# Copying the transposed mLSTM gate rows out of PSUM into `cols`

A Trainium2 kernel in raw Bass, reviewed for correctness before it was run.

## The reference

~~~python
import jax, jax.numpy as jnp
from jax import lax
import numpy as np
D_MODEL = 1024
BATCH = 1
SEQ = 256
DEPTH = 2
DEC_BATCH = 8
DEC_SEQ = 8
PAST_LEN = 256
PAGE_SIZE = 128
N_A_LAYERS = DEPTH // 2
N_B_LAYERS = DEPTH - N_A_LAYERS
A_HEADS = 8
A_DV = D_MODEL // A_HEADS
A_DK = A_DV // 2
A_HK = A_HEADS * A_DK
A_HV = A_HEADS * A_DV
A_PROJ = 2 * A_HK + 2 * A_HV + 2 * A_HEADS
MLSTM_CHUNK = 64
B_HEADS = 8
B_HD = D_MODEL // B_HEADS
B_HW = B_HEADS * B_HD
MOBA_BLOCK = 256
MOBA_TOPK = 3
PROMPT_Q_BLOCK = 16
D_FF = 2816
EPS = 1e-6
kernel_name = "yoco_mlstm_moba_macaron_step"
F32 = jnp.float32
def rmsnorm(x, g):
    xf = x.astype(F32)
    y = xf * lax.rsqrt(jnp.mean(xf * xf, axis=-1, keepdims=True) + EPS)
    return (y * g.astype(F32)).astype(x.dtype)
def swiglu(h, w_in, w_out):
    gu = h @ w_in
    g, u = jnp.split(gu, 2, axis=-1)
    return (jax.nn.silu(g) * u) @ w_out
def alibi_slopes():
    return 2.0 ** (-8.0 * jnp.arange(1, B_HEADS + 1, dtype=F32) / B_HEADS)
def mlstm_cell(q, k, v, logi, logf, c0, n0, m0, chunk):
    bt, t, nh, _ = q.shape
    dv = v.shape[-1]
    nc = t // chunk
    def to_chunks(a):
        return a.astype(F32).reshape(bt, nc, chunk, nh, -1).transpose(1, 0, 3, 2, 4)
    def gate_chunks(a):
        return a.astype(F32).reshape(bt, nc, chunk, nh).transpose(1, 0, 3, 2)
    causal = jnp.tril(jnp.ones((chunk, chunk), dtype=bool))
    def step(carry, inp):
        c, n, m = carry
        qc, kc, vc, li, lf = inp
        b = jnp.cumsum(lf, axis=-1)
        d = jnp.where(causal, b[..., :, None] - b[..., None, :] + li[..., None, :], -jnp.inf)
        inter = b + m[..., None]
        m_loc = jnp.maximum(inter, jnp.max(d, axis=-1))
        w_intra = jnp.exp(d - m_loc[..., None])
        w_inter = jnp.exp(inter - m_loc)
        sw = jnp.einsum('bhtd,bhsd->bhts', qc, kc) * w_intra
        num = w_inter[..., None] * jnp.einsum('bhtd,bhde->bhte', qc, c) + jnp.einsum('bhts,bhse->bhte', sw, vc)
        qn = w_inter * jnp.einsum('bhtd,bhd->bht', qc, n) + jnp.sum(sw, axis=-1)
        den = jnp.maximum(jnp.abs(qn), jnp.exp(-m_loc))
        hc = num / den[..., None]
        b_last = b[..., -1]
        g = b_last[..., None] - b + li
        m_new = jnp.maximum(b_last + m, jnp.max(g, axis=-1))
        a = jnp.exp(b_last + m - m_new)
        w = jnp.exp(g - m_new[..., None])
        c_new = a[..., None, None] * c + jnp.einsum('bhs,bhsd,bhse->bhde', w, kc, vc)
        n_new = a[..., None] * n + jnp.einsum('bhs,bhsd->bhd', w, kc)
        return (c_new, n_new, m_new), hc
    xs = (to_chunks(q), to_chunks(k), to_chunks(v), gate_chunks(logi), gate_chunks(logf))
    (c, n, m), hs = lax.scan(step, (c0.astype(F32), n0.astype(F32), m0.astype(F32)), xs)
    h = hs.transpose(1, 0, 3, 2, 4).reshape(bt, t, nh, dv)
    return h, c, n, m
def mlstm_mixer(h, w_in, b_gate, g_head, w_out, c0, n0, m0, chunk):
    bt, t, _ = h.shape
    proj = h @ w_in
    q, k, v, o, gates = jnp.split(proj, [A_HK, 2 * A_HK, 2 * A_HK + A_HV, 2 * A_HK + 2 * A_HV], axis=-1)
    q = q.reshape(bt, t, A_HEADS, A_DK)
    k = k.reshape(bt, t, A_HEADS, A_DK) * (A_DK ** -0.5)
    v = v.reshape(bt, t, A_HEADS, A_DV)
    gates = gates.astype(F32) + b_gate.astype(F32)
    logi = gates[..., :A_HEADS]
    logf = jax.nn.log_sigmoid(gates[..., A_HEADS:])
    hc, c, n, m = mlstm_cell(q, k, v, logi, logf, c0, n0, m0, chunk)
    hn = hc * lax.rsqrt(jnp.mean(hc * hc, axis=-1, keepdims=True) + EPS)
    hn = hn.reshape(bt, t, A_HV) * g_head.astype(F32)
    out = (jax.nn.sigmoid(o.astype(F32)) * hn).astype(h.dtype) @ w_out
    return out, c, n, m
def moba_attention(q, k, v, q_pos, q_block):
    bt, tq, nh, hd = q.shape
    tk = k.shape[1]
    nb = -(-tk // MOBA_BLOCK)
    pad = nb * MOBA_BLOCK - tk
    kb = jnp.pad(k, ((0, 0), (0, pad), (0, 0), (0, 0))).reshape(bt, nb, MOBA_BLOCK, nh, hd)
    vb = jnp.pad(v, ((0, 0), (0, pad), (0, 0), (0, 0))).reshape(bt, nb, MOBA_BLOCK, nh, hd)
    k_mean = jnp.mean(kb.astype(F32), axis=2)
    n_sel = min(MOBA_TOPK, nb)
    slopes = alibi_slopes()
    scale = hd ** -0.5
    b_idx = jnp.arange(bt)[:, None, None, None]
    h_idx = jnp.arange(nh)[None, None, :, None]
    blk_off = jnp.arange(MOBA_BLOCK, dtype=jnp.int32)
    nq = tq // q_block
    qs = q.reshape(bt, nq, q_block, nh, hd).transpose(1, 0, 2, 3, 4)
    ps = q_pos.reshape(nq, q_block)
    def attend(args):
        qc, pc = args
        own = pc // MOBA_BLOCK
        qf = qc.astype(F32)
        gate = jnp.einsum('bqhd,bnhd->bqhn', qf, k_mean)
        past = jnp.arange(nb)[None, :] < own[:, None]
        gate = jnp.where(past[None, :, None, :], gate, -jnp.inf)
        top_val, top_idx = lax.top_k(gate, n_sel)
        own_b = jnp.broadcast_to(own[None, :, None, None], (bt, q_block, nh, 1)).astype(top_idx.dtype)
        idx = jnp.concatenate([top_idx, own_b], axis=-1)
        ok = jnp.concatenate([jnp.isfinite(top_val), jnp.ones((bt, q_block, nh, 1), dtype=bool)], axis=-1)
        kg = kb[b_idx, idx, :, h_idx]
        vg = vb[b_idx, idx, :, h_idx]
        key_pos = idx[..., None] * MOBA_BLOCK + blk_off
        dist = pc[None, :, None, None, None] - key_pos
        s = jnp.einsum('bqhd,bqhnkd->bqhnk', qf, kg.astype(F32)) * scale
        s = s - slopes[None, None, :, None, None] * dist.astype(F32)
        s = jnp.where(ok[..., None] & (dist >= 0), s, -jnp.inf)
        p = jax.nn.softmax(s.reshape(bt, q_block, nh, -1), axis=-1).reshape(s.shape)
        out = jnp.einsum('bqhnk,bqhnkd->bqhd', p, vg.astype(F32))
        return out.astype(q.dtype)
    out = lax.map(attend, (qs, ps))
    return out.transpose(1, 0, 2, 3, 4).reshape(bt, tq, nh, hd)
def trunk(x, c_in, n_in, m_in, k_past, v_past, q_pos, chunk, q_block,
          g_norm, w_ffn_in, w_ffn_out, w_in_a, b_gate_a, g_head_a, w_out_a,
          g_kv, w_kv, w_q_b, w_out_b, g_final):
    bt, t, _ = x.shape
    cs, ns, ms = [], [], []
    k_new = v_new = k_all = v_all = None
    for l in range(DEPTH):
        x = x + 0.5 * swiglu(rmsnorm(x, g_norm[l, 0]), w_ffn_in[l, 0], w_ffn_out[l, 0])
        h = rmsnorm(x, g_norm[l, 1])
        if l < N_A_LAYERS:
            out, c, n, m = mlstm_mixer(h, w_in_a[l], b_gate_a[l], g_head_a[l], w_out_a[l],
                                       c_in[l], n_in[l], m_in[l], chunk)
            cs.append(c); ns.append(n); ms.append(m)
        else:
            j = l - N_A_LAYERS
            q = (h @ w_q_b[j]).reshape(bt, t, B_HEADS, B_HD)
            att = moba_attention(q, k_all, v_all, q_pos, q_block)
            out = att.reshape(bt, t, B_HW) @ w_out_b[j]
        x = x + out
        x = x + 0.5 * swiglu(rmsnorm(x, g_norm[l, 2]), w_ffn_in[l, 1], w_ffn_out[l, 1])
        if l == N_A_LAYERS - 1:
            kv = rmsnorm(x, g_kv) @ w_kv
            k_new, v_new = jnp.split(kv, 2, axis=-1)
            k_new = k_new.reshape(bt, t, B_HEADS, B_HD)
            v_new = v_new.reshape(bt, t, B_HEADS, B_HD)
            if k_past is None:
                k_all, v_all = k_new, v_new
            else:
                k_all = jnp.concatenate([k_past.astype(k_new.dtype), k_new], axis=1)
                v_all = jnp.concatenate([v_past.astype(v_new.dtype), v_new], axis=1)
    y = rmsnorm(x, g_final)
    return y, jnp.stack(cs), jnp.stack(ns), jnp.stack(ms), k_new, v_new
def setup_inputs(seed: int = 0) -> dict:
    key = jax.random.key(seed)
    ks = jax.random.split(key, 24)
    n_pages = PAST_LEN // PAGE_SIZE
    n_pool = (DEC_BATCH * n_pages * 5) // 4
    nrm = jax.random.normal
    x_prompt = nrm(ks[0], (BATCH, SEQ, D_MODEL), F32)
    x_sample = nrm(ks[1], (DEC_BATCH, DEC_SEQ, D_MODEL), F32)
    state_c = 0.1 * nrm(ks[2], (N_A_LAYERS, DEC_BATCH, A_HEADS, A_DK, A_DV), F32)
    state_n = 0.1 * nrm(ks[3], (N_A_LAYERS, DEC_BATCH, A_HEADS, A_DK), F32)
    state_m = 0.5 * nrm(ks[4], (N_A_LAYERS, DEC_BATCH, A_HEADS), F32)
    cache_k = nrm(ks[5], (n_pool, PAGE_SIZE, B_HEADS, B_HD), F32)
    cache_v = nrm(ks[6], (n_pool, PAGE_SIZE, B_HEADS, B_HD), F32)
    page_table = jax.random.permutation(ks[7], n_pool)[:DEC_BATCH * n_pages].reshape(DEC_BATCH, n_pages).astype(jnp.int32)
    g_norm = 1.0 + 0.02 * nrm(ks[8], (DEPTH, 3, D_MODEL), F32)
    w_ffn_in = nrm(ks[9], (DEPTH, 2, D_MODEL, 2 * D_FF), F32) * D_MODEL ** -0.5
    w_ffn_out = nrm(ks[10], (DEPTH, 2, D_FF, D_MODEL), F32) * D_FF ** -0.5
    w_in_a = nrm(ks[11], (N_A_LAYERS, D_MODEL, A_PROJ), F32) * D_MODEL ** -0.5
    b_gate_a = jnp.concatenate([0.1 * nrm(ks[12], (N_A_LAYERS, A_HEADS), F32),
                                3.0 + 0.1 * nrm(ks[13], (N_A_LAYERS, A_HEADS), F32)], axis=-1)
    g_head_a = 1.0 + 0.02 * nrm(ks[14], (N_A_LAYERS, A_HV), F32)
    w_out_a = nrm(ks[15], (N_A_LAYERS, A_HV, D_MODEL), F32) * A_HV ** -0.5
    g_kv = 1.0 + 0.02 * nrm(ks[16], (D_MODEL,), F32)
    w_kv = nrm(ks[17], (D_MODEL, 2 * B_HW), F32) * D_MODEL ** -0.5
    w_q_b = nrm(ks[18], (N_B_LAYERS, D_MODEL, B_HW), F32) * D_MODEL ** -0.5
    w_out_b = nrm(ks[19], (N_B_LAYERS, B_HW, D_MODEL), F32) * B_HW ** -0.5
    g_final = 1.0 + 0.02 * nrm(ks[20], (D_MODEL,), F32)
    return {"x_prompt": x_prompt, "x_sample": x_sample, "state_c": state_c, "state_n": state_n,
            "state_m": state_m, "cache_k": cache_k, "cache_v": cache_v, "page_table": page_table,
            "g_norm": g_norm, "w_ffn_in": w_ffn_in, "w_ffn_out": w_ffn_out, "w_in_a": w_in_a,
            "b_gate_a": b_gate_a, "g_head_a": g_head_a, "w_out_a": w_out_a, "g_kv": g_kv,
            "w_kv": w_kv, "w_q_b": w_q_b, "w_out_b": w_out_b, "g_final": g_final}
def reference(x_prompt, x_sample, state_c, state_n, state_m, cache_k, cache_v, page_table,
              g_norm, w_ffn_in, w_ffn_out, w_in_a, b_gate_a, g_head_a, w_out_a,
              g_kv, w_kv, w_q_b, w_out_b, g_final):
    weights = (g_norm, w_ffn_in, w_ffn_out, w_in_a, b_gate_a, g_head_a, w_out_a,
               g_kv, w_kv, w_q_b, w_out_b, g_final)
    bp, tp, _ = x_prompt.shape
    bs, ts, _ = x_sample.shape
    c0 = jnp.zeros((N_A_LAYERS, bp, A_HEADS, A_DK, A_DV), F32)
    n0 = jnp.zeros((N_A_LAYERS, bp, A_HEADS, A_DK), F32)
    m0 = jnp.zeros((N_A_LAYERS, bp, A_HEADS), F32)
    pos_p = jnp.arange(tp, dtype=jnp.int32)
    y_prompt, c_prompt, n_prompt, m_prompt, k_prompt, v_prompt = trunk(
        x_prompt, c0, n0, m0, None, None, pos_p, min(MLSTM_CHUNK, tp), PROMPT_Q_BLOCK, *weights)
    past_len = page_table.shape[1] * cache_k.shape[1]
    k_past = cache_k[page_table].reshape(bs, past_len, B_HEADS, B_HD)
    v_past = cache_v[page_table].reshape(bs, past_len, B_HEADS, B_HD)
    pos_s = past_len + jnp.arange(ts, dtype=jnp.int32)
    y_sample, c_sample, n_sample, m_sample, k_sample, v_sample = trunk(
        x_sample, state_c, state_n, state_m, k_past, v_past, pos_s, ts, 1, *weights)
    return (y_prompt, y_sample, c_prompt, n_prompt, m_prompt, k_prompt, v_prompt,
            c_sample, n_sample, m_sample, k_sample, v_sample)
_drawn_inputs = setup_inputs
def setup_inputs(seed=0):
    import zlib
    import numpy as np
    out = dict(_drawn_inputs(seed))
    spreads = {}
    factors = {'g_head_a': 5.491, 'g_kv': 8.074, 'g_final': 8.649}
    for name, (base, spread) in spreads.items():
        noise = np.random.default_rng([zlib.crc32(name.encode()), seed]).standard_normal(out[name].shape)
        drawn = base * np.exp(spread * noise) if base else spread * noise
        out[name] = __import__('jax').numpy.asarray(drawn.astype(out[name].dtype))
    for name, factor in factors.items():
        out[name] = (out[name] * factor).astype(out[name].dtype)
    return out
~~~

## The kernel before

This version failed with a data race:

~~~text
RaceCondition: Single-core race (core 0)
WRITE(cols) without proper synchronization with prior op WRITE(cols) which is Activation instruction #193, but this WRITE is only synchronized with Activation instructions through #185.
Prior Instruction I-6346 : ACT Activation out=[dt.float32@cols_set+256:[[384, 64], [1, 128]]] in=[dt.float32@bank6_set+256:[[512, 64], [1, 128]], 0, 1, 0] func=ActivationFunctionType.Copy 
Current Instruction I-6347 : ACT Activation out=[dt.float32@cols_set+352:[[384, 128], [1, 8]]] in=[dt.float32@bank6_set+384:[[512, 128], [1, 8]], 0, 1, 0] func=ActivationFunctionType.Copy  update:S[columns_done]++1
~~~

Parts that the change does not touch are left out, as marked.

~~~python
from contextlib import ExitStack
import concourse.bass as bass
from concourse import mybir
D = 1024
KT = D // 128
TP, NB, TS = 256, 8, 8
NS = NB * TS
T = TP + NS
FF = 2816
FK = FF // 128
HALF = FK // 2
H = 8
DK, DV = 64, 128
HP = H // 2
PAST, PAGE = 256, 128
NPG = PAST // PAGE
EPS = 1e-6
BIG = 3e38
PAIR = 2 * KT * 128
OUTU = HALF * 128
RAW = 4
QKV_UNITS, O_UNITS = 8, 4
C_ID, C_ONE, C_CAP, C_ND, C_NDS, C_BM, C_LAST, C_SL = 0, 128, 256, 704, 1088, 1376, 1384, 1392
C_COLS = 1400
QB, SLOT, RB = 4, 32, 160
R_HALF, R_MUL, R_NEG, R_DEL, R_M0 = 0, 256, 576, 896, 904
R_COLS = 1224
P_G, P_HEAD, P_BI, P_BF = 0, 64, 72, 73
P_COLS = 74
# ... lines 30 to 39 left out
def trunk_program(nc, w_in, w_out, w_a, w_oa, w_kv, w_q, w_ob, w_gate, x_in, par_in, con_in, row_in,
# ... lines 41 to 43 left out
    ALU, ACT, AX = mybir.AluOpType, mybir.ActivationFunctionType, mybir.AxisListType
    SLOPE = slopes()
    ctx = ExitStack()
    with ctx:
        def sb(name, shape, dt=f32, where=ctx):
            return where.enter_context(nc.sbuf_tensor(name, shape, dt))
        def sem(name):
            return ctx.enter_context(nc.semaphore(name))
# ... lines 52 to 75 left out
        with ExitStack() as ov:
            with ExitStack() as own:
# ... lines 78 to 80 left out
                kw = sb("kw", [128, 3, H * DK], f32, own)
                kwm = sb("kwm", [NS, 2, NB, DK], f32, own)
                rows = sb("rows", [128, T + 2 * TS], f32, own)
                cols = sb("cols", [128, 3, 128], f32, own)
                g40 = sb("g40", [40, T], f32, own)
                fz = sb("fz", [8, T], f32, own)
# ... lines 87 to 124 left out
        bank = [ctx.enter_context(nc.psum_tensor(f"bank{i}", [128, 512], f32)) for i in range(8)]
# ... lines 126 to 226 left out
        FFN_UNITS = FK + 2 * KT
        U_FFN = [0, 0, 0, 0]
        at = 0
        U_FFN[0] = at; at += FFN_UNITS
        U_A = at; at += QKV_UNITS + O_UNITS
        U_OA = at; at += 4
        U_FFN[1] = at; at += FFN_UNITS
        U_KV = at; at += 8
        U_FFN[2] = at; at += FFN_UNITS
        U_Q = at; at += 4
        U_OB = at; at += 4
        U_FFN[3] = at; at += FFN_UNITS
        U_END = at
        CACHE = 2 * NB
        ORDER = (0, 2, 1, 3)
        P_A = FK
        P_OA = P_A + QKV_UNITS
        P_KV = P_OA + FK
        P_Q = P_KV + 8 + FK
        P_OB = P_Q + 4
        P_FFN = [0, P_OA, P_KV + 8, P_OB]
        HALVES = {1: ((10, 0),), 2: ((10, 1),), 3: ((11, 0),), 4: ((11, 1),), 5: ((12, 0),), 6: ((12, 1),),
                  7: ((13, 0), (13, 1))}
        XB = [0, 2 * KT, 3 * KT, 5 * KT]
# ... lines 251 to 333 left out
        def _(pe):
# ... lines 335 to 411 left out
            def turn_values(p, v_unit):
                pe.wait_ge(pair_free, p + 1)
                for c in range(2):
# ... lines 415 to 418 left out
                    for t in range(3):
                        w = 128 if t < 2 else NS
                        mm = pe.transpose(bank[4 + g % 2][0:w, t * 128:t * 128 + 128],
                                          v_st[:, v_unit % 2, c, t * 128:t * 128 + w], ident)
# ... lines 423 to 431 left out
            def turn_rows():
                pe.wait_ge(rows_a, 1)
                pe.wait_ge(rows_b, 4)
                for t in range(3):
                    w = 128 if t < 2 else NS
                    pe.transpose(bank[6][0:w, t * 128:t * 128 + 128], rows[:, t * 128:t * 128 + w], ident)
                for a in range(4):
# ... lines 439 to 448 left out
            def turn_keys(t):
                if t < 2:
                    pe.wait_ge(cols_done, 3)
                else:
                    pe.wait_ge(kw_done, t - 1)
                w = 128 if t < 2 else NS
                for hp in range(HP):
                    mm = pe.transpose(bank[6 + t % 2][0:w, hp * 128:hp * 128 + 128],
# ... lines 457 to 483 left out
            def head_outputs(h):
                W = DV + 1
# ... lines 486 to 543 left out
            for h in range(H):
# ... lines 545 to 548 left out
                else:
                    pe.wait_ge(p_done, H)
                    for t in range(2):
                        pe.matmul(bank[4][0:1, :], ones[:, 0:1], kw[:, t, :], start=(t == 0), stop=(t == 1))
                    pe.matmul(bank[5][0:8, 0:8], con[0:64, C_LAST:C_LAST + 8], cols[0:64, 2, 64:72],
                              start=True, stop=True)
                if h + 1 < H:
# ... lines 556 to 610 left out
                    k, out = h % QB, bank[2 * (h // QB) + b // 4]
                    mm = pe.matmul(out[SLOT * k:SLOT * k + SLOT, 0:PAST], q_spread[:, h, b // 4, own],
                                   keys[:, :, h, :], start=False, stop=(b % 4 == 3), skip_group_check=True)
                mm.then_inc(kv_used, 1)
            def turn_probs(i):
                r = ORDER[i]
                pe.wait_ge(sm_e, i + 1)
                for pg in range(NPG):
                    pe.transpose(bank[r][:, pg * 128:pg * 128 + 128], ss[:, r, pg * PAGE:pg * PAGE + PAGE], ident)
                w = SLOT * (r % 2) + SLOT
                pe.transpose(bank[r][0:w, 256:384], ss[:, r, PAST + SLOT - w:PAST + SLOT], ident).then_inc(sm_t, 1)
            def cache_outputs(b):
                raw_at, q = raw_of_cache(NB + b), b // 4
                outs = [bank[4][:, DV * g:DV * g + DV] if q == 0 else bank[2 * g][:, 0:DV] for g in range(2)]
                own = slice(SLOT * (b % 4), SLOT * (b % 4) + SLOT)
                if b % 4 == 0:
                    pe.wait_ge(sm_tc, 6 * q + 6)
                    for h in range(H):
                        k, r = h % QB, 2 * (h // QB) + q
                        pe.matmul(outs[h // QB][SLOT * k:SLOT * k + SLOT, :],
                                  p_new[:, r, SLOT * k:SLOT * k + SLOT], v_tok[:, 2, h, 0:DV],
                                  start=(b > 0 or h < QB), stop=False, skip_group_check=True)
                pe.wait_ge(loaded[raw_at % RAW], loads_after(raw_at))
                for g in range(2):
                    r = 2 * g + q
                    for pg in range(NPG):
                        for k in range(QB):
                            v = pg * 1024 + (QB * g + k) * 128
                            mm = pe.matmul(outs[g][SLOT * k:SLOT * k + SLOT, :],
                                           p_spread[:, pg, r, k, own], raw[:, raw_at % RAW, v:v + 128],
                                           start=False, stop=(b % 4 == 3 and pg == 1), skip_group_check=True)
                    if g == 0 and b == NB - 1:
                        mm.then_inc(sm_og, 1)
                mm.then_inc(kv_used, 1)
            def turn_early_outputs():
                pe.wait_ge(sm_oc, 2)
                for g in range(2):
                    mm = pe.transpose(bank[4][:, g * 128:g * 128 + 128], o_rows[:, 2 * g, :], ident)
                mm.then_inc(sm_ot, 1)
            def turn_late_outputs(g):
                if g == 0:
                    pe.wait_ge(pr_b, H)
                    pe.wait_ge(sm_oc, 3)
                else:
                    pe.wait_ge(sm_lo, 1)
                    pe.wait_ge(sm_od, 1)
                pe.transpose(bank[5 - g][:, 0:128], o_rows[:, 2 * g + 1, :], ident).then_inc(sm_ot, 1)
            pe.wait_ge(pair_free, P_Q + 3)
            pe.wait_ge(x_ready, 4 * KT)
            prompt_scores(0)
            pe.wait_ge(pair_free, P_Q + 4)
            for r in range(4):
                new_scores(r)
            pe.wait_ge(qa_sp, 1)
            def cache_unit(c):
                if c < NB:
                    cache_scores(c)
                else:
                    cache_outputs(c - NB)
            cache_unit(0)
            cache_unit(1)
            for h in range(H):
                if h == 1:
                    pe.wait_ge(qa_sp, 2)
                if h + 1 < H:
                    cache_unit(2 * h + 2)
                    if h in (2, 4):
                        turn_probs(h - 1)
                prompt_turn(h)
                if h + 1 < H:
                    prompt_scores(h + 1)
                    cache_unit(2 * h + 3)
                    prompt_outputs(h)
                    if h in (1, 3):
                        turn_probs(h - 1)
                    if h == 5:
                        turn_early_outputs()
            turn_late_outputs(0)
            turn_late_outputs(1)
            prompt_outputs(H - 1)
            def attended_at_kt(kt):
                pe.wait_ge(pr_lo, kt + 1)
                pe.wait_ge(sm_lo, kt // 4 + 2)
            units_to_x(U_OB, P_OB, 4 * KT, 0, 4, attended_at_kt)
            ffn(3, split_at_kt(7 * KT), None, lambda: total(5))
            total(6)
        @block.scalar
        def _(sc):
            chain = Chain(sc, s_act)
            def split(n, n_at, r_val):
                for part in range(2):
                    split_half(n, n_at, r_val, part)
            def split_half(n, n_at, r_val, part):
                w = width(n_at) // 2
                if part == 0:
                    sc.wait_ge(loaded[raw_of(n_at) % RAW], r_val)
                    if n_at >= 2:
                        sc.wait_ge(unit_done, n - 1)
                sc.activation(w_hi[:, n_at % 2, part * w:part * w + w],
                              raw[:, raw_of(n_at) % RAW, part * w:part * w + w], ACT.Copy).then_inc(hi_done, 1)
            def split_at(n):
                if n < U_END:
                    split(n, n, loads_after(raw_of(n)))
            def update(j, m, norm, xr):
                sc.wait_ge(*xr)
                if norm is not None:
                    h_split(m, norm)
                square(j, m)
            def square(j, m):
                c = KT * j + m
                if c >= 2:
                    sc.wait_ge(sum_done, c - 1)
                sc.activation(sq[:, m % 2, :], x[:, m, :], ACT.Square).then_inc(sq_done, 1)
            def h_split(m, norm):
                sc.activation(h_hi[:, m, :], x[:, m, :], ACT.Copy,
                              scale=par[:, P_G + KT * norm + m:P_G + KT * norm + m + 1]).then_inc(hh_done, 1)
            def root_of(j):
                sc.wait_ge(ssq_done, j + 1)
                if j >= 1:
                    sc.wait_ge(rms_done, j)
                sc.activation(root[:, :], bank[6][:, 0:T], ACT.Sqrt, bias=epsc[:, 0:1], scale=1.0 / D
                              ).then_inc(root_done, 1)
            def hidden(f, k, k_at):
                c = k + FK * f
                sc.wait_ge(gate_ready, c + 1)
                sc.activation(act[:, k_at % 2, :], gate[:, k_at % 2, :], ACT.Silu).then_inc(silu_ready, 1)
                sc.wait_ge(hid_ready, c + 1)
                dst = f_hi[:, k, :] if isinstance(k, int) else \
                    f_hi[:, bass.ds(k, 1), :].rearrange("p a t -> p (a t)")
                sc.activation(dst, up[:, k_at % 2, :], ACT.Copy).then_inc(hid_hi, 1)
            def ffn(f, j_out, norm, post, xbase):
                u = U_FFN[f]
                post()
                with sc.Fori(0, (FK - 2) // 4) as i:
                    for j in range(1, 5):
                        n = u + j + 1
                        split(i * 4 + n, n, i * 16 + loads_after(raw_of(n)))
                        hidden(f, i * 4 + (j - 1), j - 1)
                split_at(u + FK)
                hidden(f, FK - 2, FK - 2)
                split_at(u + FK + 1)
                hidden(f, FK - 1, FK - 1)
                split_at(u + FK + 2)
                for m in range(1, KT):
                    split_at(u + FK + 2 * m + 1)
                    update(j_out, m - 1, norm, (x_ready, xbase + m))
                    split_at(u + FK + 2 * m + 2)
            split_at(0)
            sc.wait_ge(s_par, 16)
            for m in range(KT):
                update(0, m, N_A0, (s_x[m], 16))
            sc.wait_ge(s_set, 4)
            def first_post():
                split_at(1)
                root_of(0)
                sc.wait_ge(s_con, 48)
                sc.wait_ge(sel_set, 1)
                for i in range(2):
                    sc.activation(sel[32 * i:32 * i + 8, :, :],
                                  ident[0:8, 0:8].unsqueeze(2).to_broadcast([8, H, 128]), ACT.Copy).then_inc(sel_done, 1)
            ffn(0, 1, N_A1, first_post, 0)
            def copy_values(count):
                for c in range(2):
                    g = count * 2 + c
                    h = g % H
                    b = bank[4 + g % 2]
                    sc.wait_ge(tr_done, g + 1)
                    sc.activation(v_tok[:, 0:2, h, 0:DV], b[:, 0:256].rearrange("p (t d) -> p t d", t=2), ACT.Copy)
                    sc.activation(v_tok[0:NS, 2, h, 0:DV], b[0:NS, 256:384], ACT.Copy).then_inc(tr_free, 1)
            def tanh(c):
                sc.wait_ge(o_kept, c + 1)
                sc.activation(og[:, c, :], og[:, c, :], ACT.Tanh, scale=0.5).then_inc(tanh_done, 1)
            split_at(U_A + 1)
            update(1, KT - 1, N_A1, (x_ready, KT))
            root_of(1)
            split_at(U_A + 2)
            sc.wait_ge(abs_done, 1)
            chain.link(sc.activation(fa[:, :], fa[:, :], ACT.Exp, scale=-1.0))
            sc.activation(fa[:, :], fa[:, :], ACT.Ln, bias=1.0).then_inc(ln_done, 1)
            split_at(U_A + 3)
            split_at(U_A + 4)
            sc.wait_ge(zero_done, 4)
            sc.wait_ge(dm_done, 1)
            sc.activation(rows[64:72, 0:T], fa[:, :], ACT.Exp).then_inc(rows_b, 1)
            sc.activation(neg[:, T:384], fa[:, TP:T], ACT.Exp).then_inc(rows_b, 1)
            sc.wait_ge(mt_done, 1)
            sc.activation(rows[96:104, 0:T], mt[:, :], ACT.Exp, scale=-1.0).then_inc(rows_b, 1)
            sc.wait_ge(aw_done, 2)
            sc.activation(rows[32:40, 0:T], g40[0:8, :], ACT.Exp).then_inc(rows_b, 1)
            sc.wait_ge(rows_b, 2)
            sc.activation(neg_hl[0:8, :], neg[:, :], ACT.Copy).then_inc(neg_hi, 1)
            split_at(U_A + 5)
            copy_values(0)
            split_at(U_A + 6)
            copy_values(1)
            split_at(U_A + 7)
            copy_values(2)
            sc.wait_ge(rows_t, 1)
            sc.activation(cols[:, 0:2, :], bank[6][:, 0:256].rearrange("p (t r) -> p t r", t=2), ACT.Copy
                          ).then_inc(cols_done, 1)
            sc.activation(cols[0:NS, 2, :], bank[6][0:NS, 256:384], ACT.Copy)
            sc.activation(cols[:, 2, 96:104], bank[6][:, 384:392], ACT.Copy).then_inc(cols_done, 1)
            sc.wait_ge(acb_mm, 1)
            sc.activation(acb[:, :, :], bank[7][:, 0:32].rearrange("p (a h) -> p a h", a=4), ACT.Copy
                          ).then_inc(cols_done, 1)
            split_at(U_A + 8)
            copy_values(3)
            def decay(h):
                sc.wait_ge(d_done, h + 1)
                sc.activation(dmat[:, :], dmat[:, :], ACT.Exp).then_inc(w_done, 1)
            def head_squares(h):
                sc.wait_ge(head_o, h + 1)
                if h % 2 == 0:
                    if h >= 2:
                        sc.wait_ge(cp_out_s, 16 * (h // 2))
                    sc.activation(cpn[:, :], bank[2][:, 0:DV], ACT.Copy).then_inc(cp_done, 1)
                sc.wait_ge(den_done, h + 1)
                for t in range(3):
                    sc.activation(junk[:, t, :], bank[6][:, t * (DV + 1):t * (DV + 1) + DV], ACT.Square,
                                  accum_out=ssqh[:, t:t + 1]).then_inc(ssq_h, 1)
            def head_scale(h):
                sc.wait_ge(s_pow, h + 1)
                if h >= 1:
                    sc.wait_ge(ot_tr, h)
                for t in range(3):
                    sc.activation(ot[:, t, :], bank[6][:, t * (DV + 1):t * (DV + 1) + DV], ACT.Copy,
                                  scale=scl[:, t:t + 1]).then_inc(ot_done, 1)
            def z_split(h):
                sc.wait_ge(z_done, h + 1)
                sc.activation(h_hi[:, h, :], og[:, h, :], ACT.Copy).then_inc(hh_done, 1)
            decay(0)
            split_at(U_A + 9)
            tanh(0)
            for h in range(H):
                head_squares(h)
                if h + 1 < H:
                    head_scale(h)
                    decay(h + 1)
                else:
                    sc.wait_ge(unit_done, U_OA)
                    z_split(0)
                    z_split(1)
                    head_scale(h)
                    for g in range(2, H):
                        z_split(g)
                for k, part in HALVES.get(h, ()):
                    split_half(U_A + k, U_A + k, loads_after(U_A + k), part)
                if h + 1 < H:
                    tanh(h + 1)
            split_at(U_OA + 2)
            for k in range(3):
                for c in range(2):
                    update(2, 2 * k + c, None, (x_ready, KT + 2 * k + c + 1))
                if k < 2:
                    split_at(U_OA + 3 + k)
            def resplit(norm, n, x_last):
                sc.wait_ge(unit_done, n + 1)
                for m in range(KT):
                    if m == KT - 2:
                        sc.wait_ge(x_ready, x_last)
                    h_split(m, norm)
            def after_oa():
                resplit(N_A2, U_OA + 3, 2 * KT)
                square(2, 6)
                square(2, 7)
                split_at(U_FFN[1] + 1)
                root_of(2)
                sc.wait_ge(s_out, 16 * 3)
                sc.wait_ge(cn_out, 16 * H)
                sc.wait_ge(cp_out_s, 16 * H // 2)
            ffn(1, 3, N_KV, after_oa, 2 * KT)
            split_at(U_KV + 1)
            update(3, KT - 1, N_KV, (x_ready, 3 * KT))
            root_of(3)
            for k in range(1, 8):
                split_at(U_KV + k + 1)
                if k >= 6:
                    copy_values(k - 2)
            def after_kv():
                resplit(N_B0, U_KV + 7, 3 * KT)
                split_at(U_FFN[2] + 1)
                copy_values(6)
                copy_values(7)
            ffn(2, 4, N_B1, after_kv, 3 * KT)
            split_at(U_Q + 1)
            update(4, KT - 1, N_B1, (x_ready, 4 * KT))
            root_of(4)
            split_at(U_Q + 2)
            split_at(U_Q + 3)
            split_at(U_OB)
            def prompt_exp(h):
                sc.wait_ge(pr_m, 2 * h + 2)
                if h >= 2:
                    sc.wait_ge(pr_p, h - 1)
                for c, i in ((slice(0, 128), 0), (slice(128, 384), 1)):
                    sc.activation(pp[:, h % 2, c], pp[:, h % 2, c], ACT.Exp, bias=st[:, h % 2, i:i + 1],
                                  accum_out=st[:, h % 2, 2 + i:3 + i]).then_inc(pr_e, 1)
            def prompt_copy(h):
                sc.wait_ge(pr_t, h + 1)
                if h >= 2:
                    sc.wait_ge(pr_o, h - 1)
                sc.activation(pt[:, h % 2, :], bank[6][:, 0:384], ACT.Copy).then_inc(pr_tc, 1)
            def prompt_hi(h):
                sc.wait_ge(pr_o, h + 1)
                sc.activation(h_hi[:, h, 0:TP], bank[7][:, 0:TP], ACT.Copy).then_inc(pr_hi, 1)
            def sample_exp(i):
                r = ORDER[i]
                sc.wait_ge(sm_m, i + 1)
                sc.activation(ss[:, r, :], ss[:, r, :], ACT.Exp, bias=sst[:, 0, r:r + 1],
                              accum_out=sst[:, 1, r:r + 1]).then_inc(sm_e, 1)
            def sample_rows(r, out):
                sc.activation(o_rows[:, r, :], out, ACT.Copy, scale=sst[:, 2, r:r + 1]
                              ).then_inc(sm_oc, 1)
            def early_hi():
                sc.wait_ge(sm_ot, 1)
                sc.activation(h_hi[:, :, TP:TP + SLOT], bank[4][:, 0:256].rearrange("p (h x) -> p h x", h=H),
                              ACT.Copy).then_inc(sm_hi, 1)
            def late_hi(g):
                sc.wait_ge(sm_ot, g + 2)
                sc.activation(h_hi[:, 4 * g:4 * g + 4, TP + SLOT:T],
                              bank[5 - g][:, 0:128].rearrange("p (h x) -> p h x", h=QB),
                              ACT.Copy).then_inc(sm_hi, 1)
            for h in range(H):
                if h >= 1:
                    prompt_copy(h - 1)
                prompt_exp(h)
                if h in (1, 3):
                    sample_exp(h - 1)
                    sample_exp(h)
                if h == 5:
                    sc.wait_ge(kv_used, NB + 4)
                    sc.wait_ge(sm_r, 2)
                    sample_rows(0, bank[4][:, 0:DV])
                    sample_rows(2, bank[4][:, DV:2 * DV])
                if h >= 1:
                    prompt_hi(h - 1)
                if h == 6:
                    early_hi()
            sc.wait_ge(sm_og, 1)
            sc.wait_ge(sm_r, 3)
            sample_rows(1, bank[0][:, 0:DV])
            prompt_copy(H - 1)
            late_hi(0)
            late_hi(1)
            prompt_hi(H - 1)
            split_at(U_OB + 1)
            for k in range(3):
                split_at(U_OB + 2 + k)
                for c in range(2):
                    update(5, 2 * k + c, None, (x_ready, 4 * KT + 2 * k + c + 1))
            def after_ob():
                resplit(N_B2, U_OB + 3, 5 * KT)
                square(5, 6)
                square(5, 7)
                split_at(U_FFN[3] + 1)
                root_of(5)
            ffn(3, 6, None, after_ob, 5 * KT)
            update(6, KT - 1, None, (x_ready, 6 * KT))
            root_of(6)
        @block.vector
        def _(ve):
            chain = Chain(ve, s_dve)
            def split(n, n_at):
                split_half(n, n_at, 0)
                split_half(n, n_at, 1)
            def split_half(n, n_at, part):
                w = width(n_at) // 2
                c = slice(part * w, part * w + w)
                ve.wait_ge(hi_done, n * 2 + (part + 1))
                ins = ve.tensor_tensor(w_lo[:, n_at % 2, c], raw[:, raw_of(n_at) % RAW, c],
                                       w_hi[:, n_at % 2, c].bitcast(f32), ALU.subtract)
                if part:
                    ins.then_inc(lo_done, 1)
            def split_at(n):
                if n < U_END:
                    split(n, n)
            def h_lo_of(m, norm, count):
                ve.wait_ge(hh_done, count)
                ve.scalar_tensor_tensor(out=h_lo[:, m, :], in0=x[:, m, :],
                                        scalar=par[:, P_G + KT * norm + m:P_G + KT * norm + m + 1],
                                        in1=h_hi[:, m, :].bitcast(f32), op0=ALU.mult, op1=ALU.subtract
                                        ).then_inc(hl_done, 1)
            def rms_of(j):
                ve.wait_ge(root_done, j + 1)
                ve.reciprocal(rms[:, :], root[:, :]).then_inc(rms_done, 1)
                ve.wait_ge(rms_done, j + 1)
            def scaled(f, k, k_at, p):
                b = 2 * ((P_FFN[f] + k_at) % 2)
                ve.wait_ge(unit_done, k + (U_FFN[f] + 1))
                ve.tensor_tensor(gate[:, k_at % 2, :], bank[b][:, 0:T], rms[:, :], ALU.mult).then_inc(gate_ready, 1)
                ve.tensor_tensor(up[:, k_at % 2, :], bank[b + 1][:, 0:T], rms[:, :], ALU.mult).then_inc(pair_free, 1)
            def hidden(f, k, k_at):
                c = k + FK * f
                ve.wait_ge(pair_free, k + (P_FFN[f] + 1))
                ve.wait_ge(silu_ready, c + 1)
                ve.tensor_tensor(up[:, k_at % 2, :], up[:, k_at % 2, :], act[:, k_at % 2, :], ALU.mult
                                 ).then_inc(hid_ready, 1)
                ve.wait_ge(hid_hi, c + 1)
                if isinstance(k, int):
                    hi, lo = f_hi[:, k, :], f_lo[:, k, :]
                else:
# ... lines 1012 to 1136 left out
            def weigh_keys(t):
                w = 128 if t < 2 else NS
                ve.wait_ge(kt_tr, t + 1)
                ve.tensor_tensor(kw[0:w, t, :].rearrange("p (h d) -> p h d", h=H),
                                 bank[6 + t % 2][0:w, :].rearrange("p (h d) -> p h d", h=H),
                                 cols[0:w, t, 32:40].unsqueeze(2).to_broadcast([w, H, DK]), ALU.mult
                                 ).then_inc(kw_done, 1)
            ve.wait_ge(cols_done, 2)
# ... lines 1145 to 1148 left out
            def decay(h):
                hp, r = h // 2, slice(64 * (h % 2), 64 * (h % 2) + 64)
                ve.wait_ge(head_s, h + 1)
                for t, (o, i) in enumerate((((0, 256), 0), ((256, 384), 128), ((384, 448), 256))):
                    ins = ve.scalar_tensor_tensor(
                        out=dmat[:, o[0]:o[1]], in0=bank[4][:, i:i + o[1] - o[0]], scalar=cols[:, t, h:h + 1],
                        in1=con[:, C_CAP + o[0]:C_CAP + o[1]], op0=ALU.add, op1=ALU.min)
                ins.then_inc(d_done, 1)
# ... lines 1157 to 1165 left out
            def outputs(h):
# ... lines 1167 to 1172 left out
                chain.link(ve.tensor_tensor(den[:, :].unsqueeze(2), den[:, :].unsqueeze(2),
                                            cols[:, :, 96 + h:97 + h], ALU.max))
                chain.link(ve.scalar_tensor_tensor(out=den[:, :], in0=den[:, :], scalar=EPS, in1=den[:, :],
                                                   op0=ALU.mult, op1=ALU.mult))
# ... lines 1177 to 1386 left out
        def _(gp):
# ... lines 1388 to 1410 left out
            gp.memset(kT[:, :, T:384], 0.0).then_inc(zero_done, 1)
            gp.memset(cols[:, 2, :], 1.0).then_inc(zero_done, 1)
            gp.memset(pmat[:, 448:512], 0.0)
            gp.memset(qm[:, :, :, :], 0.0).then_inc(zero_done, 1)
# ... lines 1415 to 1419 left out
            def keys_of(h):
                if h >= 2:
                    gp.wait_ge(head_o, h - 1)
                gp.tensor_tensor(kwm[:, h % 2, :, :],
                                 kw[0:NS, 2, h * DK:h * DK + DK].unsqueeze(1).to_broadcast([NS, NB, DK]),
                                 con[0:NS, C_BM:C_BM + NB].unsqueeze(2).to_broadcast([NS, NB, DK]), ALU.mult
                                 ).then_inc(kwm_done, 1)
            gp.wait_ge(kw_done, 3)
# ... lines 1428 to 1455 left out
def _constants():
# ... lines 1457 to 1463 left out
    con[:, C_CAP + 256:C_CAP + 384] = np.where(s <= t[:, :128], 0.0, -BIG)
    ts = np.arange(NS)[None, :]
    con[:, C_CAP + 384:C_CAP + 448] = np.where((p < NS) & (p // TS == ts // TS) & (p <= ts), 0.0, -BIG)
    masked = -1e30
    con[:, C_ND:C_ND + 128] = np.where(t[:, :128] <= p, t[:, :128] - p, masked)
# ... lines 1469 to 1496 left out
def kernel(**inputs):
# ... lines 1498 to 1504 left out
    HK, HV = H * DK, H * DV
# ... lines 1506 to 1519 left out
    row[:, R_M0 + TP:R_M0 + T] = np.repeat(a["state_m"][0].T, TS, axis=1)
    xs = np.concatenate([a["x_prompt"].reshape(TP, D), a["x_sample"].reshape(NS, D)])
    c0 = np.empty((H, 2, DK, 4, DV + 1), np.float32)
    c0[..., 0:DV] = a["state_c"][0].reshape(4, 2, H, DK, DV).transpose(2, 1, 3, 0, 4)
# ... lines 1524 to 1547 left out
    args = {n: nc.dram_tensor(n, v.shape, mb.dt.from_np(v.dtype), kind="ExternalInput").ap()
            for n, v in arrays.items()}
    args |= {n: nc.dram_tensor(n, s, mb.dt.float32, kind="ExternalOutput").ap() for n, s in outs.items()}
# ... lines 1551 to 1563 left out
~~~

## The change

After the gate rows are transposed into bank 6, ScalarE copies them into `cols`, where later steps use them as per-partition scalars. The sample tile takes its first three row groups from the ordinary transpose. It takes its `exp(-m)` group, columns 96 to 103, from a separate result at `bank[6][:, 384:392]` that covers all 128 partitions. The change narrows the first sample copy to columns 0 to 95, so that the two copies write separate parts of `cols`.

~~~diff
--- before.py
+++ after.py
@@ -807,9 +807,9 @@
             copy_values(2)
             sc.wait_ge(rows_t, 1)
             sc.activation(cols[:, 0:2, :], bank[6][:, 0:256].rearrange("p (t r) -> p t r", t=2), ACT.Copy
                           ).then_inc(cols_done, 1)
-            sc.activation(cols[0:NS, 2, :], bank[6][0:NS, 256:384], ACT.Copy)
+            sc.activation(cols[0:NS, 2, 0:96], bank[6][0:NS, 256:352], ACT.Copy)
             sc.activation(cols[:, 2, 96:104], bank[6][:, 384:392], ACT.Copy).then_inc(cols_done, 1)
             sc.wait_ge(acb_mm, 1)
             sc.activation(acb[:, :, :], bank[7][:, 0:32].rearrange("p (a h) -> p a h", a=4), ACT.Copy
                           ).then_inc(cols_done, 1)
~~~

## The check

The check is the build for the chip, then a run in the instruction-level simulator with its race detector on. The run must end, and the outputs must be finite and agree with the reference within bounds. The ways it can end:

A. it passes
B. a data race: two accesses to the same memory (SBUF, PSUM or DRAM) that nothing orders, a PSUM bank conflict among them
C. a semaphore race: a wait that different increments can meet, or an increment or clear that is not ordered with a wait and can change what the wait sees
D. deadlock or hang: instructions wait on each other for ever, whether the build finds the cycle, the simulator stops, or the run times out
E. NaN or inf turns up in an output or on the way
F. wrong values: finite, but they differ from the reference by more than the check allows
G. a read of memory that was never written or still holds another tile's data, or an access out of bounds
H. the build refuses the kernel: no space, an operand or instruction that the hardware rules do not allow, or a check of the builder such as low-precision accumulation
I. the chip stops the program with an error

## The review, before the run

**The reported pair.** The old copy wrote `cols[0:NS, 2, :]`, elements 256 to 383 of partitions 0 to 63. The next one writes `cols[:, 2, 96:104]`, elements 352 to 359 of all 128 partitions. They overlapped on 64 partitions by 8 columns, and nothing between the two ScalarE instructions waited.

The new copy covers elements 256 to 351 and the second covers 352 to 359, so they are disjoint. Source and destination of the new copy are both [64, 96]: `bank[6][0:NS, 256:352]` into `cols[0:NS, 2, 0:96]`. The first copy, `cols[:, 0:2, :]`, ends at element 255. The report named no race between it and its equally adjacent neighbour at 256, so adjacency alone is not flagged.

**What is no longer written.** `cols[0:64, 2, 104:128]` keeps the 1.0 from `gp.memset(cols[:, 2, :], 1.0)`. ScalarE waits `zero_done` 4 long before this point, so the memset is ordered ahead of both copies. The visible row groups are 0:8, 32:40, 64:72 and 96:104. Visible readers use `cols[:, t, h:h+1]`, `32:40`, `64:72` and `96 + h`, so none reads 104:128.

**Counts.** `cols_done` still receives three increments: the two-tile copy, the 96:104 copy and `acb`. VectorE waits for 2 before using `cols`. The narrowed copy has no increment of its own, but the next instruction on the same in-order engine carries one, so a waiter for 2 also has it. `copy_values` uses the same pattern with `tr_free`. PE's `turn_keys` waits for 3 when t is 0 or 1, so banks 6 and 7 are overwritten only after ScalarE has drained them. At t=2 it waits `kw_done` 1 before reusing bank 6.

**Later readers.** PE's `cols[0:64, 2, 64:72]` matmul comes after the `cols_done` 3 wait in PE's stream. VectorE's `decay` and `outputs` follow its wait for 2. GpSimd reads `kw` after `kw_done` 3, not `cols`.

**Values in 96:104.** Partitions 0 to 63 now get these only from `bank[6][:, 384:392]`. In program order the second copy already won there, so the intended values do not change. The producer lies in the hidden part of `turn_rows`. The width of `rows`, `T + 2 * TS` = 336, equals 256 + 3·16 + 32. That fits four 32-column slices starting 16 tokens apart, one per 32-partition quadrant. On that reading the denominators of the sample tile use a quadrant layout, while key weights and decay scalars stay in token order on partitions 0 to 63. The two copies agree with that split.

**Least trusted place.** With that layout, partitions 112 to 127 of `cols[:, 2, 96:104]` come from `rows[96:104, 320:336]`. The `exp(-m)` activation writes only `0:T`, so those values rest on a hidden initialisation. The padding numerators look like zero, from `gp.memset(pmat[:, 448:512], 0.0)` and the zeroed `qm`. If the padding of `rows` were also 0, the denominator would be 0, the inverse root infinite, and `head_scale` would form 0·inf = NaN. A positive fill is safe. The 1.0 in the `cols` memset suggests that the author had this in mind, but the visible code does not close it.

The earlier run stopped at this copy, so the head loop and everything after it had not been exercised in that run. Another unsynchronised pair or a layout mismatch there remains possible.

**Other rules.** Both copies are fp32 reads of PSUM by ScalarE, start on partition 0 and stay inside a 512-column bank. No allocation, loop or wait changes, so a new deadlock or build refusal is unlikely.

A 0.58, B 0.13, C 0.02, D 0.03, E 0.08, F 0.11, G 0.03, H 0.01, I 0.01.

Forecast: A

## The result

The version passed the check. It also gave the right result on a Trainium2 chip.

## Why

**The overlap is gone.** The failing report names two ScalarE writes to `cols`. The prior one starts at element 256 with pattern `[[384, 64], [1, 128]]`. The current one starts at 352 with `[[384, 128], [1, 8]]`.

The first covered 256 to 383 on partitions 0 to 63, and the second covers 352 to 359 on all 128. They shared eight columns on 64 partitions. The report says the second write was synchronized only through Activation instruction #185, while the prior write was #193.

The new line writes `cols[0:NS, 2, 0:96]`, elements 256 to 351. The next line starts at 352, so no byte is common and no wait is needed between the two. The source, `bank[6][0:NS, 256:352]`, was narrowed by the same amount, so both sides are [64, 96].

**Touching regions were already accepted.** The copy into `cols[:, 0:2, :]` ends at element 255, directly before the next copy. The earlier report did not object to that pair, and the passing run accepts both boundaries.

**The remaining values are the intended ones.** In program order the eight-column copy came second in both versions. So `bank[6][:, 384:392]` was always meant to fill columns 96 to 103. The visible readers of the sample tile use columns `h:h + 1`, `32:40`, `64:72` and `96 + h:97 + h`, and all are still written.

Columns 104 to 127 keep the 1.0 of `gp.memset(cols[:, 2, :], 1.0)`. No visible line reads them. ScalarE passes `sc.wait_ge(zero_done, 4)` earlier in its stream than either copy.

**The counts did not move.** `cols_done` still gets three increments. The narrowed copy has none, as before, but the next ScalarE instruction carries one. VectorE waits with `ve.wait_ge(cols_done, 2)`. PE waits with `pe.wait_ge(cols_done, 3)` in `turn_keys` before it writes transposes over bank 6 or bank 7. The detector accepted these waits as covering the narrowed copy too.

**Padding partitions.** In the visible code, the `cols` values of the sample tile on partitions 64 to 127 come only from the eight-column copy and the memset, and VectorE uses `cols[:, :, 96 + h:97 + h]` on all of them. A zero there beside a zero numerator could have led to a NaN. The run was finite and matched, so the padding did no harm. Its actual value is in lines left out.

**Small slips, all not run.**
- Narrowing to `0:104` with `256:360` would keep the same eight columns shared, with the same missing order.
- Narrowing only one side would leave [64, 96] against [64, 128].
- Narrowing to `0:64` would leave 1.0 in columns 64 to 71 of the sample tile, which PE reads as `cols[0:64, 2, 64:72]`. That would change the values fed to that matmul.
- Leaving the wide copy and moving it after the eight-column copy would put the plain transpose back into columns 96 to 103 and keep the overlap.

**What is not settled.** The evidence does not show whether the old order would have given wrong numbers on a chip; the race detector stopped it first. The layout inside `bank[6][:, 384:392]` is inferred from widths. The rest of the kernel is vouched for by the passing run, not by the changed line.

## On a chip

A simulator pass leaves open what the chip's timing and left-over state can do: the Trainium skill's PSUM page says accesses by two engines that collide on one bank and quadrant raise an error, and that the written-bits are all set straight after `nrt_init` and later are as the previous kernel in that process left them. Here the version gave the right result on a Trainium2 chip, which does not cover every timing or every preceding kernel.

## The review in hindsight

The forecast was right. The deciding step was "The new copy covers elements 256 to 351 and the second covers 352 to 359, so they are disjoint", worked out from the slices and in line with the report's offsets. The next step, that the equally adjacent copy ending at element 255 drew no complaint, closed the doubt about touching regions. Listing the visible readers then found none that uses columns 104 to 127, and program order showed that the old values of 96 to 103 were overwritten anyway.

The review left the padding on partitions 112 to 127 open because the initialisation of `rows` is among the lines left out. The run settled that the result is finite. The quadrant layout behind that doubt was marked as a reading of the widths, and the run does not confirm it directly. No real flaw stands out.

## What to carry to other kernels

When a race is cured by shrinking a write instead of adding a wait, turn both access patterns into element and partition ranges and check that they share nothing. Then list every reader of the columns no longer written, and find what those columns hold now. Two writes from one engine, TensorE's matmuls apart, still count as a race where they overlap and nothing orders them, as the earlier report shows for ScalarE. Check last that the instruction carrying the increment still comes after the narrowed one.
